# A change to a kernel

A Trainium2 kernel in Tile for eight cores. Each change is traced through the code before it is run; then its result is given, and at the end why.

## The inputs

From the reference program:

~~~python
D_MODEL = 2048
BATCH = 1
SEQ = 256
DEPTH = 1
MLSTM_WIDTH = D_MODEL // 2
MLSTM_HEADS = 4
MLSTM_V_DIM = MLSTM_WIDTH // MLSTM_HEADS
MLSTM_QK_DIM = MLSTM_V_DIM // 2
MLSTM_CHUNK = 64
CONV_WIDTH = 4
S5_WIDTH = D_MODEL - MLSTM_WIDTH
S5_GROUP = 16
S5_GROUPS = S5_WIDTH // S5_GROUP
S5_STATE = 64
DT_MIN = 1e-3
DT_MAX = 1e-1
D_MIX = MLSTM_WIDTH + S5_WIDTH
QK_COLS = 2 * MLSTM_HEADS * MLSTM_QK_DIM
V_COLS = MLSTM_HEADS * MLSTM_V_DIM
O_COLS = MLSTM_WIDTH
GATE_COLS = MLSTM_HEADS
IN_COLS = QK_COLS + V_COLS + O_COLS + 2 * GATE_COLS + S5_WIDTH
D_FF = ((8 * D_MODEL // 3 + 255) // 256) * 256
EPS = 1e-6
kernel_name = "macaron_mlstm_s5_hybrid"
~~~

The reference program's inputs, by name, type and shape, before any split over the cores:

~~~text
x: bfloat16 [1, 256, 2048]
ffn1_norm: bfloat16 [1, 2048]
ffn1_w1: bfloat16 [1, 2048, 5632]
ffn1_w3: bfloat16 [1, 2048, 5632]
ffn1_w2: bfloat16 [1, 5632, 2048]
mix_norm: bfloat16 [1, 2048]
w_in: bfloat16 [1, 2048, 4104]
conv_w: bfloat16 [1, 4, 1024]
conv_b: bfloat16 [1, 1024]
b_i: bfloat16 [1, 4]
b_f: bfloat16 [1, 4]
mlstm_norm: bfloat16 [1, 1024]
lam_re: bfloat16 [1, 64, 64]
lam_im: bfloat16 [1, 64, 64]
log_dt: bfloat16 [1, 64]
b_re: bfloat16 [1, 64, 64, 16]
b_im: bfloat16 [1, 64, 64, 16]
c_re: bfloat16 [1, 64, 16, 64]
c_im: bfloat16 [1, 64, 16, 64]
d_skip: bfloat16 [1, 64, 16]
w_glu: bfloat16 [1, 1024, 1024]
b_glu: bfloat16 [1, 1024]
w_out: bfloat16 [1, 2048, 2048]
ffn2_norm: bfloat16 [1, 2048]
ffn2_w1: bfloat16 [1, 2048, 5632]
ffn2_w3: bfloat16 [1, 2048, 5632]
ffn2_w2: bfloat16 [1, 5632, 2048]
final_norm: bfloat16 [2048]
~~~

## The kernel

This version passes the check below. Parts that the changes do not touch are left out, as marked.

~~~python
from concourse import mybir
import concourse.bass as bass
from concourse.masks import make_identity, make_upper_triangular
BF = mybir.dt.bfloat16
F32 = mybir.dt.float32
FP16 = mybir.dt.float16
G8 = [list(range(8))]
A8 = ("core_a", "core_b", "hbm")
H4 = ("core_a", "core_b")
ALU = mybir.AluOpType
AF = mybir.ActivationFunctionType
EPS = 1e-6
MAGIC = 12582912.0
DBG = False
def input_shard_spec():
    return {
        "ffn1_w1": (None, None, A8), "ffn1_w3": (None, None, A8), "ffn1_w2": (None, A8, None),
        "ffn2_w1": (None, None, A8), "ffn2_w3": (None, None, A8), "ffn2_w2": (None, A8, None),
        "b_i": (None, H4), "b_f": (None, H4), "mlstm_norm": (None, A8),
        "lam_re": (None, A8, None), "lam_im": (None, A8, None), "log_dt": (None, A8),
        "b_re": (None, A8, None, None), "b_im": (None, A8, None, None),
        "c_re": (None, A8, None, None), "c_im": (None, A8, None, None),
        "d_skip": (None, A8, None), "w_glu": (None, None, A8), "b_glu": (None, A8),
    }
def kernel(tc, ins, outs):
    nc = tc.nc
    out = outs[0]
    V, S, T, GP, SY = nc.vector, nc.scalar, nc.tensor, nc.gpsimd, nc.sync
    def dbg(name, ap, dt):
        if DBG:
            d = nc.dram_tensor("dbg_" + name, list(ap.shape), dt, kind="Internal")
            SY.dma_start(out=d.ap(), in_=ap)
    with tc.sbuf_pool(name="sb", bufs=1) as sb, tc.psum_pool(name="ps", bufs=1) as pp, \
            tc.manual_schedule(engines={mybir.EngineType.PE, mybir.EngineType.Activation, mybir.EngineType.DVE}):
        cnt = [0]
        def bank(i, shape, dt=F32):
            cnt[0] += 1
            return pp.tile(shape, dt, name=f"bk{i}_{cnt[0]}", tag=f"b{i}")
        def tl(name, shape, dt=F32, **kw):
            return sb.tile(shape, dt, name=name, **kw)
        def warm(n, b):
            pw_ = bank(b, [128, 512])
            for _ in range(n):
                T.matmul(pw_[:, 0:128], lhsT=onesb[:], rhs=onesb[:], start=True, stop=True)
        dep = mybir.DependencyInfo(mybir.DependencyClass.Sync, mybir.DependencyReason.DATA)
        chain = []
        def bulk(out_, in_, window=3, after=None):
            d = SY.dma_start(out=out_, in_=in_)
            if after is not None:
                tc.add_manual_dep(d.ins, after.ins.name, dep, reason="bulk load gate")
            if window and len(chain) >= window:
                tc.add_manual_dep(d.ins, chain[-window].ins.name, dep, reason="bulk load window")
            chain.append(d)
        xrow = tl("xrow", [128, 6272], BF, tag="wvo")[:, 0:4096].rearrange("p (a d) -> p a d", a=2)
        xv = ins["x"][0].rearrange("(a p) d -> p a d", p=128)
        for t in range(2):
            SY.dma_start(out=xrow[:, t, :], in_=xv[:, t, :])
        idb = tl("idb", [128, 128], BF)
        make_identity(nc, idb[:])
        nrow = tl("nrow", [64, 128], BF)
        for i, n in enumerate(("ffn1_norm", "mix_norm", "ffn2_norm", "final_norm")):
            ap = ins[n][:] if n == "final_norm" else ins[n][0]
            S.dma_start(out=nrow[16 * i:16 * i + 16, :], in_=ap.rearrange("(o p) -> o p", p=128))
        prow = tl("prow", [12, 128], BF)
        lam = tl("lam", [128, 3, 4], BF)
        bn = tl("bn", [128, 2, 4, 16], BF)
# ... lines 67 to 69 left out
        def small_loads():
            with nc.allow_non_contiguous_dma(reason="small parameter loads"):
                for i, n in enumerate(("lam_re", "lam_im")):
                    GP.dma_start(out=lam[:, i, :], in_=ins[n][0].rearrange("(j g) p -> (g p) j", g=2))
                for gm in range(2):
                    GP.dma_start(out=lam[64 * gm:64 * gm + 64, 2, :], in_=ins["log_dt"][0].rearrange("(j g) -> g j", g=2)[gm].partition_broadcast(64))
                for i, n in enumerate(("b_re", "b_im")):
                    GP.dma_start(out=bn[:, i], in_=ins[n][0].rearrange("(j g) p h -> (g p) j h", g=2))
                for i, n in enumerate(("c_re", "c_im")):
                    GP.dma_start(out=cn[:, i, 0, :], in_=ins[n][0].rearrange("g h p -> (g h) p"))
                GP.dma_start(out=prow[10:11, :], in_=ins["b_glu"][:, :])
                GP.dma_start(out=prow[11:12, :], in_=ins["d_skip"][:, :, :].rearrange("a g h -> a (g h)"))
                GP.dma_start(out=gb[:, 0:1], in_=ins["b_i"][0].partition_broadcast(128))
                GP.dma_start(out=gb[:, 1:2], in_=ins["b_f"][0].partition_broadcast(128))
                GP.dma_start(out=gnb[:], in_=ins["mlstm_norm"][0].partition_broadcast(128))
# ... lines 85 to 90 left out
        def dyn_small():
            SY.dma_start(out=xown, in_=ins["x"][0][bass.ds(pid * 32, 32), :])
            cw, cb = ins["conv_w"][0], ins["conv_b"][:, :]
            for i in range(2):
                SY.dma_start(out=prow[4 * i:4 + 4 * i, :], in_=cw[:, bass.ds(hd * 128 + 512 * i, 128)])
                SY.dma_start(out=prow[8 + i:9 + i, :], in_=cb[:, bass.ds(hd * 128 + 512 * i, 128)])
        def load_ffn(n, win, after=None, chunks=(0, 1, 2, 3)):
            w1 = ins[n + "_w1"][0].rearrange("(o p) c -> p o c", p=128)
            w3 = ins[n + "_w3"][0].rearrange("(o p) c -> p o c", p=128)
            w13 = []
            for c in chunks:
                w = tl(f"w13_{n}{c}", [128, 4, 1408], BF, tag=f"w13_{c}")
                o = slice(4 * c, 4 * c + 4)
                a_ = after if c == chunks[0] else None
                bulk(w[:, :, 0:704], w1[:, o, :], win, a_)
                bulk(w[:, :, 768:1408], w3[:, o, 0:640], win, a_)
                bulk(w[:, :, 704:768], w3[:, o, 640:704], win, a_)
                w13.append(w)
            return w13
        def load_w2(n):
            w2d = ins[n + "_w2"][0]
            w2 = []
            for c in range(4):
                w = tl(f"w2_{n}{c}", [128, 6, 512], BF, tag=f"w2_{c}")
                cs = slice(512 * c, 512 * c + 512)
                bulk(w[:, 0:5, :], w2d[0:640, cs].rearrange("(o p) c -> p o c", p=128))
                GP.memset(w[64:128, 5, :].bitcast(F32), 0.0)
                bulk(w[0:64, 5, :], w2d[640:704, cs])
                w2.append(w)
            return w2
        w13a = load_ffn("ffn1", 3)
        dyn_small()
        w2a = load_w2("ffn1")
        onesb = tl("onesb", [128, 128], BF)
        V.memset(onesb[:], 1.0)
        onesf = tl("onesf", [128, 128])
        V.memset(onesf[:], 1.0)
        idh = tl("idh", [128, 128], FP16)
        V.tensor_copy(out=idh[:], in_=idb[:])
        idf = tl("idf", [128, 128])
        V.tensor_copy(out=idf[:], in_=idb[:])
        epsc = tl("epsc", [128, 1])
        V.memset(epsc[:], EPS)
# ... lines 134 to 137 left out
        mask4 = tl("mask4", [128, 4])
        GP.memset(mask4[:], 0.0)
        for a in range(4):
            GP.memset(mask4[32 * a:32 * a + 32, a:a + 1], 1.0)
        triu = tl("triu", [128, 128])
        make_upper_triangular(nc, triu[:], val=1.0, diag=True)
        cmask = tl("cmask", [128, 128], BF)
        GP.memset(cmask[:], 0.0)
        GP.affine_select(out=cmask[:], in_=cmask[:], compare_op=ALU.is_ge, fill=1e30,
                         base=0, pattern=[[1, 128]], channel_multiplier=-1)
        cvi = tl("cvi", [128, 69], mybir.dt.int32)
        GP.iota(cvi[:, 0:64], pattern=[[4, 64]], base=0, channel_multiplier=0)
        GP.iota(cvi[:, 64:69], pattern=[[1, 5]], base=0, channel_multiplier=0)
        cvec = tl("cvec", [128, 69])
        pmask = tl("pmask", [128, 4, 2, 16], BF)
        GP.memset(pmask[:], 0.0)
        GP.memset(pmask[0:64, :, 0, :], 1.0)
        GP.memset(pmask[64:128, :, 1, :], 1.0)
        small_loads()
        Bd = tl("Bd", [128, 5120], BF, tag="Bd")[:].rearrange("p (e r w) -> p e r w", e=4, r=2)
        GP.memset(Bd.rearrange("p e r w -> p (e r w)").bitcast(F32), 0.0)
        Cz = tl("Cz", [128, 4, 2, 4, 32], BF)
        qkp = tl("qkp", [128, 2, 259], BF)
        GP.memset(qkp[:, :, 0:3], 0.0)
        vsb = tl("vsb", [128, 2, 258], BF)
        GP.memset(vsb[:, :, 256:258], 1.0)
        Xp = tl("Xp", [128, 2, 4, 64], BF)
        GP.memset(Xp[:, :, :, 0:1], 0.0)
        S.preload_act_table_set("natural_log_exp_and_others")
        ssq = tl("ssq", [128, 2])
        sqs = tl("sqs", [128, 2048], BF, tag="wk")
        sqs2 = tl("sqs2", [128, 2048], BF, tag="wu")
        lms = tl("lms", [128, 2])
        rst = tl("rst", [128, 2])
        xs = tl("xs", [128, 4096], FP16, tag="Bt")[:].rearrange("p (a d) -> p a d", a=2)
        pw = bank(5, [128, 512])
        for i in range(90):
            T.matmul(pw[:, 0:128], lhsT=onesb[:], rhs=onesb[:], start=True, stop=True)
        ssh = tl("ssh", [128, 2, 2])
        for t in range(2):
            S.activation(out=sqs[:, 0:1024], in_=xrow[:, t, 0:1024], func=AF.Square, accum_out=ssh[:, t, 0:1])
            V.scalar_tensor_tensor(out=sqs2[:, 0:1024], in0=xrow[:, t, 1024:2048], scalar=1.0, in1=xrow[:, t, 1024:2048], op0=ALU.mult, op1=ALU.mult, accum_out=ssh[:, t, 1:2])
            V.tensor_add(out=ssq[:, t:t + 1], in0=ssh[:, t, 0:1], in1=ssh[:, t, 1:2])
        for t in range(2):
            S.activation(out=lms[:, t:t + 1], in_=ssq[:, t:t + 1], func=AF.Ln, scale=1.0 / 2048, bias=epsc[:])
            S.activation(out=rst[:, t:t + 1], in_=lms[:, t:t + 1], func=AF.Exp, scale=-0.5)
            V.tensor_scalar(out=xs[:, t, 0:1024], in0=xrow[:, t, 0:1024], scalar1=rst[:, t:t + 1], scalar2=None, op0=ALU.mult)
            V.tensor_scalar(out=xs[:, t, 1024:2048], in0=xrow[:, t, 1024:2048], scalar1=rst[:, t:t + 1], scalar2=None, op0=ALU.mult)
        pcol = bank(7, [128, 64], BF)
        T.transpose(pcol[:], nrow[:], idb[0:64, 0:64])
        colv = tl("colv", [128, 76])
        V.tensor_copy(out=colv[:, 0:64], in_=pcol[:])
        res0 = tl("res0", [128, 16, 32], tag="x0")
        cbh = tl("cbh", [128, 3])
        def late_columns():
            pcol2 = bank(7, [128, 12], BF)
            T.transpose(pcol2[:], prow[:], idb[0:12, 0:12])
            V.tensor_copy(out=colv[:, 64:76], in_=pcol2[:])
            V.tensor_scalar(out=cbh[:], in0=colv[:, 72:75], scalar1=0.5, scalar2=None, op0=ALU.mult)
            pr = bank(6, [128, 16, 32], BF)
            for o in range(16):
                T.transpose(pr[:, o, :], xown[:, o * 128:(o + 1) * 128], idb[0:32, 0:32])
            V.tensor_copy(out=res0[:], in_=pr[:])
        xT = tl("xT", [128, 4096], FP16, tag="xT")[:].rearrange("p (o t) -> p o t", o=16)
        pxs = [bank(b, [128, 4, 256], FP16) for b in range(4)]
        for t in range(2):
            ts = slice(128 * t, 128 * t + 128)
            for b in range(4):
                for k in range(4):
                    T.transpose(pxs[b][:, k, ts], xs[:, t, (4 * b + k) * 128:(4 * b + k + 1) * 128], idh[:])
                if b % 2 == 0 or (t == 1 and b == 3):
                    V.tensor_tensor(out=xT[:, 4 * b:4 * b + 4, ts], in0=pxs[b][:, :, ts],
                                    in1=colv[:, 4 * b:4 * b + 4].unsqueeze(2).broadcast_to([128, 4, 128]), op=ALU.mult)
                else:
                    for k in range(4):
                        o = 4 * b + k
                        S.activation(out=xT[:, o, ts], in_=pxs[b][:, k, ts], func=AF.Copy, scale=colv[:, o:o + 1])
        wi = ins["w_in"][0].rearrange("(o p) c -> p o c", p=128)
        wu = tl("wu", [128, 2048], BF, tag="wu")[:].rearrange("p (o c) -> p o c", o=16)
        wq = tl("wq", [128, 2048], BF, tag="wq")[:].rearrange("p (o c) -> p o c", o=16)
        wk = tl("wk", [128, 2048], BF, tag="wk")[:].rearrange("p (o c) -> p o c", o=16)
        wvo = tl("wvo", [128, 6272], BF, tag="wvo")[:].rearrange("p (o c) -> p o c", o=16)
        for c in range(4):
            o = slice(4 * c, 4 * c + 4)
            bulk(wvo[:, o, 0:256], wi[:, o, bass.ds(hd * 256 + 1024, 256)])
            bulk(wvo[:, o, 256:384], wi[:, o, bass.ds(pid * 128 + 2048, 128)])
            with nc.allow_non_contiguous_dma(reason="gate columns"):
                bulk(wvo[:, o, 384:392], wi[:, o, 3072:3080])
            bulk(wu[:, o, :], wi[:, o, bass.ds(pid * 128 + 3080, 128)])
            bulk(wq[:, o, :], wi[:, o, bass.ds(hd * 128, 128)])
            bulk(wk[:, o, :], wi[:, o, bass.ds(hd * 128 + 512, 128)])
        wglu = tl("wglu", [128, 8, 128], BF)
        bulk(wglu[:], ins["w_glu"][0].rearrange("(o p) c -> p o c", p=128))
        state = {}
        gbf = tl("gbf", [128, 2])
        gnh = tl("gnh", [128, 128])
        def precompute_vec():
# ... lines 235 to 271 left out
            L = tl("L", [128, 2, 4, 5])
# ... lines 273 to 311 left out
            W = tl("W", [128, 2, 4, 4])
# ... lines 313 to 334 left out
        def precompute_pe():
            L = state["L"]
# ... lines 337 to 344 left out
            V.tensor_scalar(out=c0[:, 1, :], in0=ctm[:, 1, :], scalar1=-1.0, scalar2=None, op0=ALU.mult)
            state["c0"] = c0
            g1 = tl("g1", [128, 576], tag="t0")[:, 0:512].rearrange("p (a b c) -> p a b c", a=4, b=4, c=32)
            g2 = tl("g2", [128, 576], tag="t1")[:, 0:512].rearrange("p (a b c) -> p a b c", a=4, b=4, c=32)
            Lb = [L[:, i, :, 1:5].rearrange("p j e -> p e j").unsqueeze(3).broadcast_to([128, 4, 4, 32]) for i in range(2)]
            cb_ = [ctm[:, i, :].rearrange("p (j w) -> p j w", w=32).unsqueeze(1).broadcast_to([128, 4, 4, 32]) for i in range(2)]
            dst = [Cz[:, :, i] for i in range(2)]
            V.tensor_mul(out=g1[:], in0=Lb[0], in1=cb_[0])
            GP.tensor_mul(out=g2[:], in0=Lb[1], in1=cb_[1])
            V.tensor_sub(out=dst[0], in0=g1[:], in1=g2[:])
            g3 = tl("g3", [128, 576], tag="t2")[:, 0:512].rearrange("p (a b c) -> p a b c", a=4, b=4, c=32)
            g4 = tl("g4", [128, 576], tag="t3")[:, 0:512].rearrange("p (a b c) -> p a b c", a=4, b=4, c=32)
            nL = tl("nL", [128, 4, 5])
            V.tensor_scalar(out=nL[:], in0=L[:, 1], scalar1=-1.0, scalar2=None, op0=ALU.mult)
            nLb = nL[:, :, 1:5].rearrange("p j e -> p e j").unsqueeze(3).broadcast_to([128, 4, 4, 32])
            V.tensor_mul(out=g3[:], in0=nLb, in1=cb_[0])
            GP.tensor_mul(out=g4[:], in0=Lb[0], in1=cb_[1])
            V.tensor_sub(out=dst[1], in0=g3[:], in1=g4[:])
            dgw = tl("dgw", [128, 8, 128], BF)
            for j in range(8):
                GP.tensor_scalar(out=dgw[:, j, :], in0=idb[:], scalar1=colv[:, 64 + j:65 + j], scalar2=None, op0=ALU.mult)
            state["dgw"] = dgw
        def precompute_k():
            c0 = state["c0"]
            pk = bank(4, [128, 4, 128])
            for d in range(4):
                for j in range(4):
                    for ri in range(2):
                        T.matmul(pk[:, d, 32 * j:32 * j + 32], lhsT=Bd[:, d, ri, 128 * j:128 * j + 128],
                                 rhs=c0[:, ri, 32 * j:32 * j + 32], start=ri == 0, stop=ri == 1)
            Tm = tl("Tm", [128, 4, 128], BF)
            V.scalar_tensor_tensor(out=Tm[:, 0, :], in0=idf[:], scalar=colv[:, 75:76], in1=pk[:, 0, :], op0=ALU.mult, op1=ALU.add)
            S.activation(out=Tm[:, 1:4, :], in_=pk[:, 1:4, :], func=AF.Copy)
            state["Tm"] = Tm
        def precompute_bt(es):
            if not es[0]:
                state["Bt"] = tl("Bt", [128, 4096], BF, tag="Bt")[:].rearrange("p (e r j s) -> p e r j s", e=4, r=2, j=4)
            Bt = state["Bt"]
            for e in es:
                pb = bank(5 if e % 2 == 0 else 4, [128, 2, 4, 128], BF)
                for ri in range(2):
                    for j in range(4):
                        T.transpose(pb[:, ri, j, :], Bd[:, e, ri, 128 * j:128 * j + 128], idb[:])
                (S.copy if e % 2 else V.tensor_copy)(out=Bt[:, e], in_=pb[:])
        precompute_vec()
        def ffn_w13_chunk(psf, w, c, xr):
            if c < 3:
                for kk in range(4):
                    for f in range(6):
                        mm13(psf, w, c, kk, f, xr)
            else:
                for f in (5, 0, 1, 2, 3, 4):
                    for kk in range(4):
                        mm13(psf, w, c, kk, f, xr)
        def mm13(psf, w, c, kk, f, xr):
            k = 4 * c + kk
            x_ = xr(k)
            if f < 5:
                T.matmul(psf[f][:, 0, :], lhsT=w[:, kk, 128 * f:128 * f + 128], rhs=x_, start=k == 0, stop=k == 15, skip_group_check=True)
                T.matmul(psf[f][:, 1, :], lhsT=w[:, kk, 768 + 128 * f:896 + 128 * f], rhs=x_, start=False, stop=k == 15, skip_group_check=True)
            else:
                T.matmul(psf[5][:, 0, :], lhsT=w[:, kk, 640:768], rhs=x_, start=k == 0, stop=k == 15, skip_group_check=True)
        def ffn_act(psf, rb, n):
            g = tl("g_" + n, [128, 6, 256], BF, tag="g")
            V.memset(g[64:128, 5, :], 0.0)
            pend = []
            def finish():
                if pend:
                    pt, f, s, h3 = pend.pop()
                    V.tensor_mul(out=g[pt, f, :], in0=s[pt, :], in1=h3)
            for f in (5, 0, 1, 2, 3, 4):
                s = tl(f"s{n}{f}", [128, 256], tag="sact", bufs=2)
                pt = slice(0, 64) if f == 5 else slice(0, 128)
                h1 = psf[f][pt, 0, :]
                h3 = psf[5][64:128, 0, :] if f == 5 else psf[f][:, 1, :]
                if rb is None:
                    S.activation(out=s[pt, :], in_=h1, func=AF.Silu)
                else:
                    h = tl(f"h{n}{f}", [128, 576], tag=f"t{f % 3}")[:, 0:512].rearrange("p (a t) -> p a t", a=2)
                    if f == 5:
                        V.tensor_mul(out=h[0:64, 0, :], in0=h1, in1=rb[0:64, :])
                        V.tensor_mul(out=h[0:64, 1, :], in0=h3, in1=rb[64:128, :])
                    else:
                        V.tensor_mul(out=h, in0=psf[f][:], in1=rb[:].unsqueeze(1).broadcast_to([128, 2, 256]))
                    S.activation(out=s[pt, :], in_=h[pt, 0, :], func=AF.Silu)
                    h3 = h[pt, 1, :]
                finish()
                pend.append((pt, f, s, h3))
            finish()
            return g
        YB = ((6, 7), (0, 1), (2, 3), (4, 5))
        yst = {}
        def y_chunk(n, c, emit, scale, early=None):
            py = early[c] if early and c in early else [bank(YB[c][i], [128, 2, 256]) for i in range(2)]
            for dk in range(4):
                o = py[dk // 2][:, dk % 2, :]
                if early is None:
                    emit(o, c, dk)
                else:
                    if c not in early:
                        emit(o, c, dk, 0)
                    emit(o, c, dk, 1)
            ys = yst[n][:, 1024 * c:1024 * c + 1024].rearrange("p (s k t) -> p s k t", s=8, k=4)
            for i in range(2):
                o_ = ys[:, :, 2 * i:2 * i + 2, :].rearrange("p s k t -> p k s t")
                i_ = py[i][:].rearrange("p k (s t) -> p k s t", t=32)
                if i == 1 and c == 3:
                    V.tensor_scalar(out=o_[:, 0], in0=i_[:, 0], scalar1=scale, scalar2=None, op0=ALU.mult)
                    S.activation(out=o_[:, 1], in_=i_[:, 1], func=AF.Copy, scale=scale)
                elif i == 0:
                    V.tensor_scalar(out=o_, in0=i_, scalar1=scale, scalar2=None, op0=ALU.mult)
                else:
                    S.activation(out=o_, in_=i_, func=AF.Copy, scale=scale)
            return ys
# ... lines 459 to 462 left out
        class Exchange:
            def __init__(self, n, cc, sem0, res, gcol, do_ag):
                self.n, self.cc, self.sem0, self.res, self.gcol, self.do_ag = n, cc, sem0, res, gcol, do_ag
                self.rr = rrs
                self.xn = None
                self.inc = {}
                self.sq = {}
                if do_ag:
                    self.ag = ags
                    self.rall = tl(f"rall{n}", [128, 8, 32])
            def shared(self):
                return [self.rall[:]]
            def send(self, c, ys):
                self.inc[c] = self.cc.remote_dma_broadcast_einops(
                    self.rr[c], ys.rearrange("p s k t -> p s (k t)"), remote_sem=self.cc.sems[self.sem0 + c],
                    rearrange="R p S f -> S p R f")
            def reduce(self, c):
                n = self.n
                if c == 0:
                    self.xn = tl(f"xn{n}", [128, 16, 32], tag="x0" if n == "b" else "x1")
                self.cc.wait_inc(self.cc.sems[self.sem0 + c], self.inc[c], acquire=[self.rr[c]])
                psm = bank(6, [128, 4, 32])
                for r in range(8):
                    T.matmul(psm[:].rearrange("p k t -> p (k t)"), lhsT=idb[:], rhs=self.rr[c][:, r, :], start=r == 0, stop=r == 7)
                xn = self.xn[:, 4 * c:4 * c + 4, :]
                V.tensor_add(out=xn, in0=psm[:], in1=self.res()[:, 4 * c:4 * c + 4, :])
                if self.do_ag:
                    xg = tl(f"xg{n}{c}", [128, 4, 32], BF, tag=f"xg{c}")
                    self.lastx = V.tensor_tensor(out=xg[:], in0=xn, in1=colv[:, self.gcol + 4 * c:self.gcol + 4 * c + 4].unsqueeze(2).broadcast_to([128, 4, 32]), op=ALU.mult)
                    self.inc[4 + c] = self.cc.remote_dma_broadcast_einops(
                        self.ag[c].rearrange("p s k t -> p s (k t)"), xg[:].rearrange("p k t -> p (k t)"),
                        remote_sem=self.cc.sems[self.sem0 + 4 + c], repeat="R p f -> S p R f")
                sq = tl(f"sq{n}{c}", [128, 4, 32], BF, tag=f"sq{c}")
                S.activation(out=sq[:], in_=xn, func=AF.Square)
                self.sq[c] = sq
            def ss(self, cs):
                if 0 in cs:
                    self.pss = bank(7, [128, 32])
                for c in cs:
                    for k in range(4):
                        T.matmul(self.pss[:], lhsT=onesb[:], rhs=self.sq[c][:, k, :], start=c == 0 and k == 0, stop=c == 3 and k == 3)
                if 3 in cs:
                    n = self.n
                    lm = tl(f"lm{n}", [128, 32], tag="lm")
                    S.activation(out=lm[:], in_=self.pss[:], func=AF.Ln, scale=1.0 / 2048, bias=epsc[:])
                    self.r = tl(f"r{n}", [128, 32], tag="rown")
                    S.activation(out=self.r[:], in_=lm[:], func=AF.Exp, scale=-0.5)
                    if self.do_ag:
                        self.inc[8] = self.cc.remote_dma_broadcast_einops(
                            self.rall[:], self.r[:], remote_sem=self.cc.sems[self.sem0 + 8], repeat="R p f -> S p R f")
            def xr(self, c):
                self.cc.wait_inc(self.cc.sems[self.sem0 + 4 + c], self.inc[4 + c], acquire=[self.ag[c]])
            def rb(self):
                self.cc.wait_inc(self.cc.sems[self.sem0 + 8], self.inc[8], acquire=[self.rall[:]])
                return self.rall[:].rearrange("p r f -> p (r f)")
        yall = tl("yall", [128, 8, 256], BF)[:]
        rca = tl("rca", [128, 8, 1])
        ex1 = Exchange("a", None, 0, lambda: res0, 16, True)
        ex2 = Exchange("b", None, 10, lambda: ex1.xn, 32, True)
        ex3 = Exchange("c", None, 19, lambda: ex2.xn, 48, True)
        with tc.collective(replica_groups=G8, shared_outs=[rall_[:], agall[:], yall, rca[:]] + ex1.shared() + ex2.shared() + ex3.shared(), sems=28) as cc:
            ex1.cc = ex2.cc = ex3.cc = cc
            psf = [bank(i, [128, 2, 256]) for i in range(6)]
            for c in range(4):
                if c == 2:
                    late_columns()
                if c == 3:
                    precompute_pe()
                ffn_w13_chunk(psf, w13a[c], c, lambda k: xT[:, k, :])
            g = ffn_act(psf, None, "a")
            def emit_w2(w2, g):
                def f_(o, c, dk):
                    for f in (5, 0, 1, 2, 3, 4):
                        T.matmul(o, lhsT=w2[c][:, f, 128 * dk:128 * dk + 128], rhs=g[:, f, :], start=f == 5, stop=f == 4)
                return f_
            def exchange_y(n, ex, emit, scale, fill=None, early=None):
                yst[n] = tl("ys" + n, [128, 4096], BF, tag="xT")
                for c in range(3):
                    ex.send(c, y_chunk(n, c, emit, scale, early))
                ex.reduce(0)
                ex.send(3, y_chunk(n, 3, emit, scale, early))
                ex.reduce(1)
                if fill:
                    fill(0)
                ex.reduce(2)
                if fill:
                    fill(1)
            exchange_y("a", ex1, emit_w2(w2a, g), 0.5)
            wo = tl("wo", [128, 5120], BF, tag="Bd")[:, 0:4096].rearrange("p (i d) -> p i d", i=2)
            bulk(wo[:, 0, :], ins["w_out"][0][bass.ds(pid * 128, 128), :])
            bulk(wo[:, 1, :], ins["w_out"][0][bass.ds(pid * 128 + 1024, 128), :])
            uq = bank(0, [128, 2, 256])
            kg = bank(1, [128, 512])
            kk_ = kg[:, 0:256]
            pg = kg[:, 256:272].rearrange("p (t g) -> p t g", t=2)
            pv = [bank(2 + t, [128, 384]) for t in range(2)]
            state["xc"] = {}
            def xcopy(c):
                ex1.xr(c)
                xc = tl(f"xc{c}", [128, 1152], BF, tag=f"t{1 + c}")[:, 0:1024].rearrange("p (k t) -> p k t", k=4)
                state["last"] = V.tensor_copy(out=xc.rearrange("p k (s t) -> p k s t", t=32), in_=ex1.ag[c].rearrange("p s k t -> p s k t").rearrange("p s k t -> p k s t"))
                state["xc"][c] = xc
            def proj(c, what):
                xc = state["xc"][c]
                for w_ in what:
                    for kk in range(4):
                        k = 4 * c + kk
                        x_ = xc[:, kk, :]
                        if w_ == "u":
                            T.matmul(uq[:, 0, :], lhsT=wu[:, k, :], rhs=x_, start=k == 0, stop=k == 15, skip_group_check=True)
                        elif w_ == "q":
                            T.matmul(uq[:, 1, :], lhsT=wq[:, k, :], rhs=x_, start=False, stop=k == 15, skip_group_check=True)
                        elif w_ == "k":
                            T.matmul(kk_, lhsT=wk[:, k, :], rhs=x_, start=False, stop=k == 15, skip_group_check=True)
                        elif w_ == "g":
                            for t in range(2):
                                T.matmul(pg[:, t, :], lhsT=xc[:, kk, 128 * t:128 * t + 128], rhs=wvo[:, k, 384:392], start=k == 0 and t == 0, stop=k == 15,
                                         skip_group_check=True)
                        else:
                            t = int(w_)
                            T.matmul(pv[t][:], lhsT=xc[:, kk, 128 * t:128 * t + 128], rhs=wvo[:, k, 0:384], start=k == 0, stop=k == 15)
            S.preload_act_table_set("natural_log_exp_and_others")
            xcopy(0)
            proj(0, "ugq")
            ex1.reduce(3)
            proj(0, "k01")
            xcopy(1)
            precompute_k()
            ex1.ss((0, 1, 2, 3))
            proj(1, "ugqk01")
            xcopy(2)
            xcopy(3)
            w13b = load_ffn("ffn2", 3, state["last"], (0, 1))
            precompute_bt((0, 1, 2, 3))
            sm = bank(5, [128, 16])
            proj(2, "ugqk01")
            rbm = ex1.rb()
            for t in range(2):
                T.matmul(sm[:, t:t + 1], lhsT=rbm[0:1, 128 * t:128 * t + 128], rhs=onesf[0:1, 0:1], start=True, stop=True)
            rcol = tl("rcol", [128, 2])
            V.tensor_copy(out=rcol[:], in_=sm[:, 0:2])
            rcolh = tl("rcolh", [128, 2])
            V.tensor_scalar(out=rcolh[:], in0=rcol[:], scalar1=0.5, scalar2=None, op0=ALU.mult)
            proj(3, "ug")
            u_sb = tl("u_sb", [128, 4, 64], BF)
            V.tensor_tensor(out=u_sb[:], in0=uq[:, 0, :].rearrange("p (c s) -> p s c", s=4), in1=rbm.rearrange("p (c s) -> p s c", s=4), op=ALU.mult)
            gsel = tl("gsel", [128, 2, 8])
# ... lines 610 to 619 left out
            S.activation(out=l1[:], in_=ef[:], func=AF.Ln, bias=onesf[:, 0:1])
            S.preload_act_table_set("silu_and_others")
            V.tensor_scalar(out=lic[:], in0=gsel[:, :, bass.ds(vhd, 1)].rearrange("p a b -> p (a b)"), scalar1=gbf[:, 0:1], scalar2=None, op0=ALU.add)
            proj(3, "q")
            V.tensor_tensor(out=qkp[:, 0, 3:259], in0=uq[:, 1, :], in1=rbm, op=ALU.mult)
            lf = tl("lf", [128, 2])
            V.scalar_tensor_tensor(out=lf[:], in0=fc[:], scalar=0.0, in1=l1[:], op0=ALU.min, op1=ALU.subtract)
            pe_ = bank(4, [128, 2, 4, 64])
            Bt, Tm, dgw = state["Bt"], state["Tm"], state["dgw"]
            def emit_e(ri):
                for j in range(4):
                    for s in range(4):
                        T.matmul(pe_[:, ri, j, :], lhsT=Bt[:, 3 - s, ri, j, :], rhs=u_sb[:, s, :], start=s == 0, stop=s == 3)
            emit_e(0)
            emit_e(1)
            proj(3, "k")
            V.tensor_tensor(out=qkp[:, 1, 3:259], in0=kk_, in1=rbm, op=ALU.mult)
            T.matmul(sm[:, 2:3], lhsT=triu[:], rhs=lf[:, 0:1], start=True, stop=True)
            T.matmul(sm[:, 3:4], lhsT=triu[:], rhs=lf[:, 1:2], start=True, stop=False)
            T.matmul(sm[:, 3:4], lhsT=onesf[:], rhs=lf[:, 0:1], start=False, stop=True)
            sc, nsn, decay, rot = state["sc"], state["nsn"], state["decay"], state["rot"]
            cosb = sc[:, 0, :, 0:64].unsqueeze(1).broadcast_to([128, 2, 4, 64])
            sin_, nsin = sc[:, 1, :, 0:64], nsn[:]
            za = tl("za", [128, 1152], BF, tag="t0")[:, 0:512].rearrange("p (a b c) -> p a b c", a=2, b=4)
# ... lines 644 to 646 left out
            xb = zb.rearrange("p a b c -> p (a b c)")[:, 0:504].rearrange("p (a b c) -> p a b c", a=2, b=4)
            V.tensor_tensor(out=za[:], in0=pe_[:], in1=cosb, op=ALU.mult)
            Fc = tl("Fc", [128, 2])
            V.tensor_copy(out=Fc[:], in_=sm[:, 2:4])
            ac = tl("ac", [128, 2])
            V.tensor_sub(out=ac[:], in0=lic[:], in1=Fc[:])
            V.tensor_tensor(out=zb[:, 0], in0=pe_[:, 1], in1=sin_, op=ALU.mult)
            V.tensor_tensor(out=zb[:, 1], in0=pe_[:, 0], in1=nsin, op=ALU.mult)
            pa = bank(6, [1, 256])
            for t in range(2):
                T.matmul(pa[:, 128 * t:128 * t + 128], lhsT=ac[:, t:t + 1], rhs=idf[:], start=True, stop=True)
            pcv = bank(0, [128, 2, 256])
            for i in range(2):
                for j in range(4):
                    T.matmul(pcv[:, i, :], lhsT=dgw[:, 4 * i + j, :], rhs=qkp[:, i, j:j + 256], start=j == 0, stop=j == 3)
            pM = bank(1, [128, 384])
            T.matmul(pM[:, 0:128], lhsT=idb[:], rhs=cmask[:], start=True, stop=False, skip_group_check=True)
            T.matmul(pM[:, 256:384], lhsT=idb[:], rhs=cmask[:], start=False, stop=False, skip_group_check=True)
            mrow = tl("mrow", [1, 256])
            V.tensor_tensor_scan(out=mrow[:], data0=pa[:], data1=nrowc[:], initial=0.0, op0=ALU.max, op1=ALU.max)
# ... lines 667 to 735 left out
            for t in range(2):
                S.activation(out=tho[:, t, :], in_=pv[t][:, 256:384], func=AF.Tanh, scale=rcolh[:, t:t + 1])
            for t in range(2):
                V.scalar_tensor_tensor(out=og[:, t, :], in0=tho[:, t, :], scalar=1.0, in1=gnh[:], op0=ALU.add, op1=ALU.mult)
# ... lines 740 to 744 left out
                T.matmul(pz[:], lhsT=wglu[:, r, :], rhs=yall[:, r, :], start=r == 0, stop=r == 7)
            tz = tl("tz", [128, 576], tag="t2")[:, 0:256]
            S.activation(out=tz[:], in_=pz[:], func=AF.Tanh, scale=0.5, bias=cbh[:, 2:3])
            warm(6, 7)
            hm = tl("hm", [128, 2, 128], BF)
            pT = bank(5, [128, 256], BF)
            hT = tl("hT", [128, 2, 256], BF)
            for t in range(2):
                V.scalar_tensor_tensor(out=hm[:, t, :], in0=pN[t][:, bass.ds(vhalf * 128, 128)], scalar=fac[:, t:t + 1], in1=og[:, t, :], op0=ALU.mult, op1=ALU.mult)
                T.transpose(pT[:, 128 * t:128 * t + 128], hm[:, t, :], idb[:])
            V.tensor_copy(out=hT[:, 0, :], in_=pT[:])
            V.scalar_tensor_tensor(out=hT[:, 1, :], in0=tz[:], scalar=1.0, in1=yh[:], op0=ALU.add, op1=ALU.mult)
            warm(5, 7)
            def emit_wo(o, c, dk, i):
                D = 4 * c + dk
                T.matmul(o, lhsT=wo[:, i, 128 * D:128 * D + 128], rhs=hT[:, i, :], start=i == 0 and dk % 2 == 0, stop=i == 1, skip_group_check=True)
# ... lines 761 to 787 left out
            def ss_col(c):
                for k in range(4):
                    for a in range(4):
                        T.matmul(pfin[32 * a:32 * a + 32, :], lhsT=ex3.sq[c][:, k, :], rhs=onesb[:, 0:1], start=c == 0 and k == 0,
                                 stop=c == 3 and k == 3, tile_position=(0, 32 * a), skip_group_check=True)
            po = [bank(c, [128, 2, 4, 128], BF) for c in range(4)]
            def out_transpose(c):
                ex3.xr(c)
                for h in range(2):
                    for k in range(4):
                        for a in range(4):
                            T.transpose(po[c][32 * a:32 * a + 32, h, k, :], ex3.ag[c][:, 4 * h + a, k, :], idb[:], tile_position=(0, 32 * a))
# ... lines 800 to 817 left out
            def out_piece(c, h, eng):
                ds = slice(512 * c, 512 * c + 512)
                if eng is V:
                    V.tensor_scalar(out=osb[:, h, ds], in0=po[c][:, h].rearrange("p a b -> p (a b)"), scalar1=rsel[:, h:h + 1], scalar2=None, op0=ALU.mult)
                else:
                    S.activation(out=osb[:, h, ds], in_=po[c][:, h].rearrange("p a b -> p (a b)"), func=AF.Copy, scale=rsel[:, h:h + 1])
# ... lines 824 to 830 left out
~~~

## The check

Each version is built for the chip and then run in the instruction-level simulator with its race detector on. The run must end, and the outputs must be finite and agree with the reference within bounds. A version can fail by a data race, a semaphore race, a deadlock, NaN or inf, wrong values, a read of memory that it has not written, or a refusal by the build. The simulator fills memory that was never written with NaN and refuses most reads of bytes that still belong to an earlier tile. Tile gives a tile its slot at its first write; tiles of one tag take their slots in the order in which the code first writes them, while other ready work may be reordered; a deadlock over slots is found when the kernel is built. The race detector takes semaphore waits and drains, with what follows from them, as order. Queue order serves between TensorE's matmuls and transposes, except in the row-tile case below; on another engine it does not order a compute instruction's write after an earlier compute instruction's read, whatever the distance. It also counts as data races, when nothing orders them, two engines on one PSUM bank and 32-partition quadrant, reads included; two matmuls from different row tiles of one tiling mode into one bank and quadrant; and two Pool instructions in which different Q7 cores both read or both write the same 16 partitions, the cores being counted from each operand's start partition. A wait on an engine's compute instruction covers its earlier compute instructions. Most reads of SBUF or PSUM bytes last written under another tensor's name are refused, padding included.

## Change 1, to the kernel above

~~~diff
--- before.py
+++ after.py
@@ -54,11 +54,15 @@
         xrow = tl("xrow", [128, 6272], BF, tag="wvo")[:, 0:4096].rearrange("p (a d) -> p a d", a=2)
         xv = ins["x"][0].rearrange("(a p) d -> p a d", p=128)
         for t in range(2):
-            SY.dma_start(out=xrow[:, t, :], in_=xv[:, t, :])
+            for h in range(2):
+                SY.dma_start(out=xrow[:, t, 1024 * h:1024 * h + 1024], in_=xv[:, t, 1024 * h:1024 * h + 1024])
         idb = tl("idb", [128, 128], BF)
         make_identity(nc, idb[:])
-        nrow = tl("nrow", [64, 128], BF)
-        for i, n in enumerate(("ffn1_norm", "mix_norm", "ffn2_norm", "final_norm")):
+        S.preload_act_table_set("natural_log_exp_and_others")
+        nrow1 = tl("nrow1", [16, 128], BF)
+        S.dma_start(out=nrow1[:], in_=ins["ffn1_norm"][0].rearrange("(o p) -> o p", p=128))
+        nrow = tl("nrow", [48, 128], BF)
+        for i, n in enumerate(("mix_norm", "ffn2_norm", "final_norm")):
             ap = ins[n][:] if n == "final_norm" else ins[n][0]
             S.dma_start(out=nrow[16 * i:16 * i + 16, :], in_=ap.rearrange("(o p) -> o p", p=128))
         prow = tl("prow", [12, 128], BF)
@@ -100,11 +104,13 @@
             w13 = []
             for c in chunks:
                 w = tl(f"w13_{n}{c}", [128, 4, 1408], BF, tag=f"w13_{c}")
-                o = slice(4 * c, 4 * c + 4)
                 a_ = after if c == chunks[0] else None
-                bulk(w[:, :, 0:704], w1[:, o, :], win, a_)
-                bulk(w[:, :, 768:1408], w3[:, o, 0:640], win, a_)
-                bulk(w[:, :, 704:768], w3[:, o, 640:704], win, a_)
+                step = 2 if n == "ffn1" and c == 0 else 4
+                for q in range(0, 4, step):
+                    o, qs = slice(4 * c + q, 4 * c + q + step), slice(q, q + step)
+                    bulk(w[:, qs, 0:704], w1[:, o, :], win, a_)
+                    bulk(w[:, qs, 768:1408], w3[:, o, 0:640], win, a_)
+                    bulk(w[:, qs, 704:768], w3[:, o, 640:704], win, a_)
                 w13.append(w)
             return w13
         def load_w2(n):
@@ -125,8 +131,6 @@
         V.memset(onesb[:], 1.0)
         onesf = tl("onesf", [128, 128])
         V.memset(onesf[:], 1.0)
-        idh = tl("idh", [128, 128], FP16)
-        V.tensor_copy(out=idh[:], in_=idb[:])
         idf = tl("idf", [128, 128])
         V.tensor_copy(out=idf[:], in_=idb[:])
         epsc = tl("epsc", [128, 1])
@@ -163,16 +167,19 @@
         GP.memset(vsb[:, :, 256:258], 1.0)
         Xp = tl("Xp", [128, 2, 4, 64], BF)
         GP.memset(Xp[:, :, :, 0:1], 0.0)
-        S.preload_act_table_set("natural_log_exp_and_others")
         ssq = tl("ssq", [128, 2])
         sqs = tl("sqs", [128, 2048], BF, tag="wk")
         sqs2 = tl("sqs2", [128, 2048], BF, tag="wu")
         lms = tl("lms", [128, 2])
         rst = tl("rst", [128, 2])
-        xs = tl("xs", [128, 4096], FP16, tag="Bt")[:].rearrange("p (a d) -> p a d", a=2)
+        dg = tl("dg", [128, 2, 128], FP16)
         pw = bank(5, [128, 512])
-        for i in range(90):
+        for i in range(60):
             T.matmul(pw[:, 0:128], lhsT=onesb[:], rhs=onesb[:], start=True, stop=True)
+        pcol = bank(7, [128, 16], BF)
+        T.transpose(pcol[:], nrow1[:], idb[0:16, 0:16])
+        colv = tl("colv", [128, 76])
+        V.tensor_copy(out=colv[:, 0:16], in_=pcol[:])
         ssh = tl("ssh", [128, 2, 2])
         for t in range(2):
             S.activation(out=sqs[:, 0:1024], in_=xrow[:, t, 0:1024], func=AF.Square, accum_out=ssh[:, t, 0:1])
@@ -181,37 +188,33 @@
         for t in range(2):
             S.activation(out=lms[:, t:t + 1], in_=ssq[:, t:t + 1], func=AF.Ln, scale=1.0 / 2048, bias=epsc[:])
             S.activation(out=rst[:, t:t + 1], in_=lms[:, t:t + 1], func=AF.Exp, scale=-0.5)
-            V.tensor_scalar(out=xs[:, t, 0:1024], in0=xrow[:, t, 0:1024], scalar1=rst[:, t:t + 1], scalar2=None, op0=ALU.mult)
-            V.tensor_scalar(out=xs[:, t, 1024:2048], in0=xrow[:, t, 1024:2048], scalar1=rst[:, t:t + 1], scalar2=None, op0=ALU.mult)
-        pcol = bank(7, [128, 64], BF)
-        T.transpose(pcol[:], nrow[:], idb[0:64, 0:64])
-        colv = tl("colv", [128, 76])
-        V.tensor_copy(out=colv[:, 0:64], in_=pcol[:])
+            V.tensor_scalar(out=dg[:, t, :], in0=idf[:], scalar1=rst[:, t:t + 1], scalar2=None, op0=ALU.mult)
         res0 = tl("res0", [128, 16, 32], tag="x0")
         cbh = tl("cbh", [128, 3])
         def late_columns():
-            pcol2 = bank(7, [128, 12], BF)
-            T.transpose(pcol2[:], prow[:], idb[0:12, 0:12])
-            V.tensor_copy(out=colv[:, 64:76], in_=pcol2[:])
+            pcol2 = bank(7, [128, 60], BF)
+            T.transpose(pcol2[:, 0:48], nrow[:], idb[0:48, 0:48])
+            T.transpose(pcol2[:, 48:60], prow[:], idb[0:12, 0:12])
+            V.tensor_copy(out=colv[:, 16:76], in_=pcol2[:])
             V.tensor_scalar(out=cbh[:], in0=colv[:, 72:75], scalar1=0.5, scalar2=None, op0=ALU.mult)
             pr = bank(6, [128, 16, 32], BF)
             for o in range(16):
                 T.transpose(pr[:, o, :], xown[:, o * 128:(o + 1) * 128], idb[0:32, 0:32])
             V.tensor_copy(out=res0[:], in_=pr[:])
         xT = tl("xT", [128, 4096], FP16, tag="xT")[:].rearrange("p (o t) -> p o t", o=16)
-        pxs = [bank(b, [128, 4, 256], FP16) for b in range(4)]
         for t in range(2):
             ts = slice(128 * t, 128 * t + 128)
             for b in range(4):
+                px = bank(4 * t + b, [128, 4, 128])
                 for k in range(4):
-                    T.transpose(pxs[b][:, k, ts], xs[:, t, (4 * b + k) * 128:(4 * b + k + 1) * 128], idh[:])
+                    T.matmul(px[:, k, :], lhsT=xrow[:, t, (4 * b + k) * 128:(4 * b + k + 1) * 128], rhs=dg[:, t, :], start=True, stop=True)
                 if b % 2 == 0 or (t == 1 and b == 3):
-                    V.tensor_tensor(out=xT[:, 4 * b:4 * b + 4, ts], in0=pxs[b][:, :, ts],
+                    V.tensor_tensor(out=xT[:, 4 * b:4 * b + 4, ts], in0=px[:],
                                     in1=colv[:, 4 * b:4 * b + 4].unsqueeze(2).broadcast_to([128, 4, 128]), op=ALU.mult)
                 else:
                     for k in range(4):
                         o = 4 * b + k
-                        S.activation(out=xT[:, o, ts], in_=pxs[b][:, k, ts], func=AF.Copy, scale=colv[:, o:o + 1])
+                        S.activation(out=xT[:, o, ts], in_=px[:, k, :], func=AF.Copy, scale=colv[:, o:o + 1])
         wi = ins["w_in"][0].rearrange("(o p) c -> p o c", p=128)
         wu = tl("wu", [128, 2048], BF, tag="wu")[:].rearrange("p (o c) -> p o c", o=16)
         wq = tl("wq", [128, 2048], BF, tag="wq")[:].rearrange("p (o c) -> p o c", o=16)
@@ -351,7 +354,6 @@
             dst = [Cz[:, :, i] for i in range(2)]
             V.tensor_mul(out=g1[:], in0=Lb[0], in1=cb_[0])
             GP.tensor_mul(out=g2[:], in0=Lb[1], in1=cb_[1])
-            V.tensor_sub(out=dst[0], in0=g1[:], in1=g2[:])
             g3 = tl("g3", [128, 576], tag="t2")[:, 0:512].rearrange("p (a b c) -> p a b c", a=4, b=4, c=32)
             g4 = tl("g4", [128, 576], tag="t3")[:, 0:512].rearrange("p (a b c) -> p a b c", a=4, b=4, c=32)
             nL = tl("nL", [128, 4, 5])
@@ -359,11 +361,14 @@
             nLb = nL[:, :, 1:5].rearrange("p j e -> p e j").unsqueeze(3).broadcast_to([128, 4, 4, 32])
             V.tensor_mul(out=g3[:], in0=nLb, in1=cb_[0])
             GP.tensor_mul(out=g4[:], in0=Lb[0], in1=cb_[1])
-            V.tensor_sub(out=dst[1], in0=g3[:], in1=g4[:])
+            state["cz"] = ((dst[0], g1, g2), (dst[1], g3, g4))
             dgw = tl("dgw", [128, 8, 128], BF)
             for j in range(8):
                 GP.tensor_scalar(out=dgw[:, j, :], in0=idb[:], scalar1=colv[:, 64 + j:65 + j], scalar2=None, op0=ALU.mult)
             state["dgw"] = dgw
+        def cz_finish():
+            for d_, a_, b_ in state["cz"]:
+                V.tensor_sub(out=d_, in0=a_[:], in1=b_[:])
         def precompute_k():
             c0 = state["c0"]
             pk = bank(4, [128, 4, 128])
@@ -376,16 +381,16 @@
             V.scalar_tensor_tensor(out=Tm[:, 0, :], in0=idf[:], scalar=colv[:, 75:76], in1=pk[:, 0, :], op0=ALU.mult, op1=ALU.add)
             S.activation(out=Tm[:, 1:4, :], in_=pk[:, 1:4, :], func=AF.Copy)
             state["Tm"] = Tm
-        def precompute_bt(es):
-            if not es[0]:
-                state["Bt"] = tl("Bt", [128, 4096], BF, tag="Bt")[:].rearrange("p (e r j s) -> p e r j s", e=4, r=2, j=4)
-            Bt = state["Bt"]
-            for e in es:
-                pb = bank(5 if e % 2 == 0 else 4, [128, 2, 4, 128], BF)
+        def precompute_bt():
+            Bt = tl("Bt", [128, 4, 2, 128], BF)
+            pb = bank(5, [128, 8, 128], BF)
+            for e in range(4):
                 for ri in range(2):
                     for j in range(4):
-                        T.transpose(pb[:, ri, j, :], Bd[:, e, ri, 128 * j:128 * j + 128], idb[:])
-                (S.copy if e % 2 else V.tensor_copy)(out=Bt[:, e], in_=pb[:])
+                        T.transpose(pb[32 * j:32 * j + 32, 2 * e + ri, :], Bd[:, e, ri, 160 * j:160 * j + 32], idb[:], tile_position=(0, 32 * j))
+            V.tensor_copy(out=Bt[:, 0:2], in_=pb[:, 0:4, :].rearrange("p (e r) s -> p e r s", r=2))
+            S.copy(out=Bt[:, 2:4], in_=pb[:, 4:8, :].rearrange("p (e r) s -> p e r s", r=2))
+            state["Bt"] = Bt
         precompute_vec()
         def ffn_w13_chunk(psf, w, c, xr):
             if c < 3:
@@ -436,11 +441,11 @@
         yst = {}
         def y_chunk(n, c, emit, scale, early=None):
             py = early[c] if early and c in early else [bank(YB[c][i], [128, 2, 256]) for i in range(2)]
+            if early is None:
+                emit(py, c)
             for dk in range(4):
                 o = py[dk // 2][:, dk % 2, :]
-                if early is None:
-                    emit(o, c, dk)
-                else:
+                if early is not None:
                     if c not in early:
                         emit(o, c, dk, 0)
                     emit(o, c, dk, 1)
@@ -531,23 +536,32 @@
                 ffn_w13_chunk(psf, w13a[c], c, lambda k: xT[:, k, :])
             g = ffn_act(psf, None, "a")
             def emit_w2(w2, g):
-                def f_(o, c, dk):
-                    for f in (5, 0, 1, 2, 3, 4):
-                        T.matmul(o, lhsT=w2[c][:, f, 128 * dk:128 * dk + 128], rhs=g[:, f, :], start=f == 5, stop=f == 4)
+                def f_(py, c):
+                    fs = (5, 0, 1, 2, 3, 4)
+                    order = [(f, dk) for f in fs for dk in range(4)] if c == 0 else [(f, dk) for dk in range(4) for f in fs]
+                    for f, dk in order:
+                        T.matmul(py[dk // 2][:, dk % 2, :], lhsT=w2[c][:, f, 128 * dk:128 * dk + 128], rhs=g[:, f, :],
+                                 start=f == 5 and dk % 2 == 0, stop=f == 4, skip_group_check=True)
                 return f_
             def exchange_y(n, ex, emit, scale, fill=None, early=None):
                 yst[n] = tl("ys" + n, [128, 4096], BF, tag="xT")
-                for c in range(3):
+                lag = 2 if early is None else 3
+                for c in range(4):
+                    if c >= lag:
+                        ex.reduce(c - lag)
+                        if fill:
+                            fill(c - lag)
                     ex.send(c, y_chunk(n, c, emit, scale, early))
-                ex.reduce(0)
-                ex.send(3, y_chunk(n, 3, emit, scale, early))
-                ex.reduce(1)
-                if fill:
-                    fill(0)
-                ex.reduce(2)
-                if fill:
-                    fill(1)
-            exchange_y("a", ex1, emit_w2(w2a, g), 0.5)
+                for c in range(4 - lag, 3):
+                    ex.reduce(c)
+            state["xc"] = {}
+            def xcopy(c):
+                ex1.xr(c)
+                xc = tl(f"xc{c}", [128, 1152], BF, tag=f"t{1 + c}")[:, 0:1024].rearrange("p (k t) -> p k t", k=4)
+                state["last"] = V.tensor_copy(out=xc.rearrange("p k (s t) -> p k s t", t=32), in_=ex1.ag[c].rearrange("p s k t -> p k s t"))
+                state["xc"][c] = xc
+            cz_finish()
+            exchange_y("a", ex1, emit_w2(w2a, g), 0.5, lambda c: xcopy(0) if c == 1 else None)
             wo = tl("wo", [128, 5120], BF, tag="Bd")[:, 0:4096].rearrange("p (i d) -> p i d", i=2)
             bulk(wo[:, 0, :], ins["w_out"][0][bass.ds(pid * 128, 128), :])
             bulk(wo[:, 1, :], ins["w_out"][0][bass.ds(pid * 128 + 1024, 128), :])
@@ -556,12 +570,6 @@
             kk_ = kg[:, 0:256]
             pg = kg[:, 256:272].rearrange("p (t g) -> p t g", t=2)
             pv = [bank(2 + t, [128, 384]) for t in range(2)]
-            state["xc"] = {}
-            def xcopy(c):
-                ex1.xr(c)
-                xc = tl(f"xc{c}", [128, 1152], BF, tag=f"t{1 + c}")[:, 0:1024].rearrange("p (k t) -> p k t", k=4)
-                state["last"] = V.tensor_copy(out=xc.rearrange("p k (s t) -> p k s t", t=32), in_=ex1.ag[c].rearrange("p s k t -> p s k t").rearrange("p s k t -> p k s t"))
-                state["xc"][c] = xc
             def proj(c, what):
                 xc = state["xc"][c]
                 for w_ in what:
@@ -582,18 +590,17 @@
                             t = int(w_)
                             T.matmul(pv[t][:], lhsT=xc[:, kk, 128 * t:128 * t + 128], rhs=wvo[:, k, 0:384], start=k == 0, stop=k == 15)
             S.preload_act_table_set("natural_log_exp_and_others")
-            xcopy(0)
+            xcopy(1)
             proj(0, "ugq")
             ex1.reduce(3)
             proj(0, "k01")
-            xcopy(1)
             precompute_k()
             ex1.ss((0, 1, 2, 3))
             proj(1, "ugqk01")
             xcopy(2)
             xcopy(3)
             w13b = load_ffn("ffn2", 3, state["last"], (0, 1))
-            precompute_bt((0, 1, 2, 3))
+            precompute_bt()
             sm = bank(5, [128, 16])
             proj(2, "ugqk01")
             rbm = ex1.rb()
@@ -627,16 +634,16 @@
             pe_ = bank(4, [128, 2, 4, 64])
             Bt, Tm, dgw = state["Bt"], state["Tm"], state["dgw"]
             def emit_e(ri):
-                for j in range(4):
-                    for s in range(4):
-                        T.matmul(pe_[:, ri, j, :], lhsT=Bt[:, 3 - s, ri, j, :], rhs=u_sb[:, s, :], start=s == 0, stop=s == 3)
+                for s in range(4):
+                    for j in range(4):
+                        T.matmul(pe_[:, ri, j, :], lhsT=Bt[32 * j:32 * j + 32, 3 - s, ri, :], rhs=u_sb[32 * j:32 * j + 32, s, :],
+                                 start=ri == 0 and s == 0 and j == 0, stop=s == 3, tile_position=(32 * j, 0), skip_group_check=True)
             emit_e(0)
             emit_e(1)
-            proj(3, "k")
-            V.tensor_tensor(out=qkp[:, 1, 3:259], in0=kk_, in1=rbm, op=ALU.mult)
             T.matmul(sm[:, 2:3], lhsT=triu[:], rhs=lf[:, 0:1], start=True, stop=True)
             T.matmul(sm[:, 3:4], lhsT=triu[:], rhs=lf[:, 1:2], start=True, stop=False)
             T.matmul(sm[:, 3:4], lhsT=onesf[:], rhs=lf[:, 0:1], start=False, stop=True)
+            proj(3, "k")
             sc, nsn, decay, rot = state["sc"], state["nsn"], state["decay"], state["rot"]
             cosb = sc[:, 0, :, 0:64].unsqueeze(1).broadcast_to([128, 2, 4, 64])
             sin_, nsin = sc[:, 1, :, 0:64], nsn[:]
@@ -650,6 +657,7 @@
             V.tensor_copy(out=Fc[:], in_=sm[:, 2:4])
             ac = tl("ac", [128, 2])
             V.tensor_sub(out=ac[:], in0=lic[:], in1=Fc[:])
+            V.tensor_tensor(out=qkp[:, 1, 3:259], in0=kk_, in1=rbm, op=ALU.mult)
             V.tensor_tensor(out=zb[:, 0], in0=pe_[:, 1], in1=sin_, op=ALU.mult)
             V.tensor_tensor(out=zb[:, 1], in0=pe_[:, 0], in1=nsin, op=ALU.mult)
             pa = bank(6, [1, 256])
@@ -745,7 +753,6 @@
                 T.matmul(pz[:], lhsT=wglu[:, r, :], rhs=yall[:, r, :], start=r == 0, stop=r == 7)
             tz = tl("tz", [128, 576], tag="t2")[:, 0:256]
             S.activation(out=tz[:], in_=pz[:], func=AF.Tanh, scale=0.5, bias=cbh[:, 2:3])
-            warm(6, 7)
             hm = tl("hm", [128, 2, 128], BF)
             pT = bank(5, [128, 256], BF)
             hT = tl("hT", [128, 2, 256], BF)
~~~

### Trace

1. The hunks in the diff's order.
 - xrow: four loads of 1024 columns.
 - `nrow` becomes `nrow1` [16,128] and `nrow` [48,128]; the activation preload moves up.
 - `load_ffn`: chunk 0 of ffn1 is loaded in two halves.
 - `idh` and `xs` go; `dg` [128,2,128] FP16 arrives; warm-up falls to 60; `pcol` is [128,16] in bank 7.
 - `late_columns`: 60 columns in bank 7.
 - xT: matmuls against `dg` into banks 4t+b.
 - `Cz` subtractions move to `cz_finish`.
 - `precompute_bt`: `Bt` [128,4,2,128] under its own tag, `pb` in bank 5, column tiles.
 - `y_chunk`/`emit_w2`: new signature, order and start flags.
 - `exchange_y`: lag; `xcopy(0)` moves inside it.
 - `emit_e`: K=32 row tiles into bank 4.
 - `proj(3,"k")` and the `qkp[:,1]` write move; `warm(6, 7)` goes.

2. xrow: h=0 covers 0:1024 and h=1 covers 1024:2048, for t=0 and t=1. All 4096 columns are written under the name xrow before the squares and matmuls. In `load_ffn`, q=0 gives source blocks 0:2 and slots 0:2; q=2 gives 2:4 and 2:4. Chunk 1 has step 4, giving 4:8 and 0:4. Coverage is complete, and each load is in the chain with window 3. Closed.

3. Columns of colv: `pcol` fills 0:16 from ffn1_norm. In `late_columns`, `T.transpose(pcol2[:, 0:48], nrow[:]...)` and `pcol2[:, 48:60]` fill 60 bf16 columns, copied to 16:76. The order mix, ffn2, final gives bases 16, 32, 48, the gcols used. The second transpose starts at byte 96, a 4-byte boundary, with an even count, and bf16 transposes never accumulate. The xT loop reads only colv 0:16. Nothing printed reads 16:76 before `late_columns` at c==2; `precompute_vec` is partly left out.

4. xT: is `T.matmul(px[:, k, :], lhsT=xrow..., rhs=dg[:, t, :], start=True...)` right? The result is xrow block transposed times diag(rst), the scaled transpose. Four outputs of 128 fp32 make 2048 bytes, one bank. Each start clears bits only, and each region receives one matmul, so earlier data stays. For t=0, b=0 uses bank 0; for t=1, b=1 uses bank 5 after `pw`; t=1, b=3 uses bank 7 after `pcol` is copied. The `psf` tiles in banks 0 to 5 come later in code order. `dg` is written by V from `idf`, which is written earlier. bf16 against FP16 matches the operand pair of the ffn1 matmuls. V and S read px with one tensor input from PSUM each. Closed.

5. Cz: g1 to g4 hold tags t0 to t3 until `cz_finish()`. It runs after `ffn_act(psf, None, "a")`, whose rb-None branch makes no `t` tile. `xcopy(0)` takes t1 afterwards, when g2 has been read. No cycle of slots appears. The left-out part of `precompute_pe` is not judged.

6. `emit_w2`: c=0 runs (5,0) start, (5,1) no start, (5,2) start, (5,3) no start, then f=0. Bank 6 holds dk 0 and 1. The start of (5,0) clears the bank's bits, so (5,1) overwrites its own columns; f=0 adds to both. Bank 7 is the same with dk 2 and 3. For c=1, dk=0 runs all six f, then dk=1 f=5 has no start. Its columns' bits were cleared by dk=0's start and untouched since, so it overwrites. dk=2 starts the other bank. Sums are right.

7. `exchange_y("a")`: lag=2. c=0: send 0. c=1: send 1. c=2: reduce 0, then fill(0) does nothing, send 2. c=3: reduce 1, fill(1) runs `xcopy(0)`, send 3. Then reduce 2. Can `xcopy(0)` block for ever? It needs every core's reduce(0) broadcast, which needs every send(0); both precede the wait on all cores. No cycle. The xc0 read of `ag[0]` follows `ex1.xr(0)`. With early given, lag is 3: c=3 does reduce 0 and fill(0), then reduce 1 and 2, and fill(1) is no longer called. Whether a call passes both fill and early lies in the left-out lines, so no finding is drawn.

8. `precompute_bt`: `pb` is 8×128 bf16, 2048 bytes, bank 5. For j=0 the source is columns 0:32 and the output partitions 0:32; j=3 takes 480:512 into 96:128, with `tile_position=(0, 96)`. Bd's inner width is 640, so the indices fit. The old window 128j:128j+128 contains 160j:160j+32; which columns are nonzero is set by left-out lines. Column tiles write disjoint quadrants, which the Trainium skill's PSUM page permits in one bank. V and S both read `pb`; the same-bank pair of engines within one tensor is serialized by the framework. Closed.

9. `emit_e`: `pe_ = bank(4, [128, 2, 4, 64])` is 2×4×64×4 = 2048 bytes, one bank. First trips:
 - ri=0,s=0,j=0: lhsT `Bt[0:32,3,0,:]`, rhs `u_sb[0:32,0,:]`, `tile_position=(0,0)`, output bytes 0:256 of all 128 partitions, start true.
 - j=1: rows 32:64, position (32,0), bytes 256:512 of all 128 partitions.
 - Middle, s=2,j=2: rows 64:96, bytes 512:768.
 - Last, ri=1,s=3,j=3: rows 96:128, bytes 1792:2048.

 The operands are legal: starting partitions match the row positions, and M is 128 columns at column tile 0. The start flag on the first alone clears the bank's bits, so on values alone the sums would come out.

10. What orders j=0 against j=1? Both write bank 4 in quadrants 0 to 3, from row tiles 0 and 32 of one 32-row mode. Their bytes are disjoint, but the check counts bank and quadrant. They are adjacent on TensorE; the loop contains no other engine's instruction and no wait. Both `Bt` and `u_sb` are ready before the loop, so waits on them can only stand before it. The framework leaves two TensorE instructions to queue order. The Trainium skill's "PSUM — Partial Sum Buffer" says that row tiles may not access one bank at the same time, that software must synchronize them, and that such writes were measured to raise the collision error at four or more fp32 columns. Here there are 64. The old `emit_e` used full 128-row operands, so every pair was of one row tile. This is a data race on every schedule, repeated at each change of j: 32 matmuls, each next to one from another row tile.

11. The remainder: `proj(3, "k")` fills `kk_` in bank 1 before the moved `qkp[:, 1, 3:259]` write reads it. That read precedes `pM = bank(1...)` and the convolution on `qkp[:, i, ...]`. The `sm` matmuls need only `lf` and `triu`. Removing `warm(6, 7)` removes no consumed value. `xs` leaving tag Bt and the smaller `Bt` do not suggest growth. Closed.

12. Weighing: the steps before `emit_e` hold on their printed lines. The dropped fill(1) is open on unseen lines and would come later. The unordered row-tile writes into bank 4 are certain wherever `emit_e(0)` runs. The forecast is a data race of the PSUM bank kind, met first there.

Verdict before the run: it fails with a data race (chance of passing: 4 in 100).

### Result

The version failed with a data race.

~~~text
concourse.bass_interp.WorkerRaceCondition: Worker process crashed during simulation: 2 (exit code 1), 3 (exit code 1), 5 (exit code 1), 6 (exit code 1), 7 (exit code 1), 8 (exit code 1)
Worker 2 raised bass_rust.PsumBankConflict: PSUM bank conflict (core 1): PE WRITE(bk4_40_1189) and the earlier PE WRITE(bk4_40_1189) both use PSUM bank 6, partitions 0-31, and nothing orders them: the earlier instruction is PE instruction #1198 and engine PE is only synchronized with PE instructions through #1172. PSUM collision: two Tensor Engine matmuls from different row tiles (stationary operands at SBUF partitions 0 and 32, tiling mode 32x128) write the same PSUM bank quadrant (partitions 0-127 and 0-127) without ordering. The PE array runs different row tiles of one tiling mode concurren [cut]
Prior Instruction I-1190 :  PE Matmult out=[dt.float32@bk4_40_1189_set:[[512, 128], [1, 64]]] in=[dt.bfloat16@u_sb_1166_set:[[256, 32], [1, 64]], dt.bfloat16@Bt_1082_set+768:[[1024, 32], [1, 128]]] start_tensor_calc=True stop_tensor_calc=False tile_size=(32, 128) tile_position=(0, 0) ldweights=False  layer=timed_kernel
Current Instruction I-1191 :  PE Matmult out=[dt.float32@bk4_40_1189_set+64:[[512, 128], [1, 64]]] in=[dt.bfloat16@u_sb_1166_set+8192:[[256, 32], [1, 64]], dt.bfloat16@Bt_1082_set+33536:[[1024, 32], [1, 128]]] start_tensor_calc=False stop_tensor_calc=False tile_size=(32, 128) tile_position=(32, 0) ldweights=False  layer=timed_kernel
Prior Instruction Traceback:
File "kernel.py", line 641, in kernel
emit_e(0)
File "kernel.py", line 639, in emit_e
T.matmul(pe_[:, ri, j, :], lhsT=Bt[32 * j:32 * j + 32, 3 - s, ri, :], rhs=u_sb[32 * j:32 * j + 32, s, :],
~~~

## Trying a fix

Steps 9 and 10 found this. I-1190 and I-1191 are the j=0 and j=1 matmuls of `emit_e(0)`: stationary partitions 0 and 32, mode 32x128, one `bk4` tile, PSUM bank 6. PE is synchronized only through #1172, before #1198. The message is cut at "concurren".

~~~diff
--- before.py
+++ after.py
@@ -632,11 +632,11 @@
             lf = tl("lf", [128, 2])
             V.scalar_tensor_tensor(out=lf[:], in0=fc[:], scalar=0.0, in1=l1[:], op0=ALU.min, op1=ALU.subtract)
-            pe_ = bank(4, [128, 2, 4, 64])
+            pe_ = [bank(b, [128, 2, 64]) for b in (4, 0, 6, 7)]
             Bt, Tm, dgw = state["Bt"], state["Tm"], state["dgw"]
             def emit_e(ri):
                 for s in range(4):
                     for j in range(4):
-                        T.matmul(pe_[:, ri, j, :], lhsT=Bt[32 * j:32 * j + 32, 3 - s, ri, :], rhs=u_sb[32 * j:32 * j + 32, s, :],
-                                 start=ri == 0 and s == 0 and j == 0, stop=s == 3, tile_position=(32 * j, 0), skip_group_check=True)
+                        T.matmul(pe_[j][:, ri, :], lhsT=Bt[32 * j:32 * j + 32, 3 - s, ri, :], rhs=u_sb[32 * j:32 * j + 32, s, :],
+                                 start=ri == 0 and s == 0, stop=s == 3, tile_position=(32 * j, 0), skip_group_check=True)
             emit_e(0)
             emit_e(1)
@@ -653,5 +653,6 @@
             xa = tl("xa", [128, 1152], BF, tag="t3")[:, 0:504].rearrange("p (a b c) -> p a b c", a=2, b=4)
             xb = zb.rearrange("p a b c -> p (a b c)")[:, 0:504].rearrange("p (a b c) -> p a b c", a=2, b=4)
-            V.tensor_tensor(out=za[:], in0=pe_[:], in1=cosb, op=ALU.mult)
+            for j in range(4):
+                V.tensor_tensor(out=za[:, :, j, :], in0=pe_[j][:], in1=sc[:, 0, j, 0:64].unsqueeze(1).broadcast_to([128, 2, 64]), op=ALU.mult)
             Fc = tl("Fc", [128, 2])
             V.tensor_copy(out=Fc[:], in_=sm[:, 2:4])
@@ -659,6 +660,7 @@
             V.tensor_sub(out=ac[:], in0=lic[:], in1=Fc[:])
             V.tensor_tensor(out=qkp[:, 1, 3:259], in0=kk_, in1=rbm, op=ALU.mult)
-            V.tensor_tensor(out=zb[:, 0], in0=pe_[:, 1], in1=sin_, op=ALU.mult)
-            V.tensor_tensor(out=zb[:, 1], in0=pe_[:, 0], in1=nsin, op=ALU.mult)
+            for j in range(4):
+                V.tensor_tensor(out=zb[:, 0, j, :], in0=pe_[j][:, 1, :], in1=sin_[:, j, :], op=ALU.mult)
+                V.tensor_tensor(out=zb[:, 1, j, :], in0=pe_[j][:, 0, :], in1=nsin[:, j, :], op=ALU.mult)
             pa = bank(6, [1, 256])
             for t in range(2):
~~~

Each row tile gets its own bank, and each bank its own first start, so no two row tiles meet in one. The printed users of tags b0, b6 and b7 are read before `emit_e`; `pcv` and `pa` follow the z reads, so no slot cycle shows. Left-out lines might read `pe_` whole or hold a bank, and the dropped `fill(1)` might surface. These unseen lines are the main risk; a pass is more likely than not. Chance of passing: 73 in 100.

The patched version passed the check.

The run confirms that the race is gone and that neither the unseen lines nor the altered `fill` calls, which the forecast named as risks, made the check fail; a chip run was not made. The patch cures the fault and keeps the K=32 row tiles. It gives up some slack: tags b0, b6 and b7 are also occupied, so `pcv` and `pa` wait for the z reads, and three Vector instructions become twelve. No other printed place shows the slip.

## Why change 1 failed

The deciding rule is on the Trainium skill's PSUM page: different row tiles may not access one bank at the same time, and software must keep them apart. Disjoint columns and queue order do not serve there. Before the change, full-height operands put every matmul of `emit_e` in one row tile.

A chip would be harmed too: that page measured error 1004 for such writes at four or more fp32 columns, and here there are 64. This kernel on a chip: not run.

The trace in hindsight. Step 10 decided it, with the operands and byte ranges from step 9. Its count of 32 matmuls, each beside one of another row tile, holds. The "bank 4" of the trace is tag b4, not the physical bank number in the message.

One statement in step 11 is false: the `sm` matmuls do not need only `lf` and `triu`, since the third has `lhsT=onesf[:]`. `onesf` is written long before, so the slip did not bear on the verdict.

Step 8 left the nonzero columns of `Bd` to unseen lines, and step 5 left part of `precompute_pe`. Step 7 left open whether a call passes both fill and early. The patched version leaves the `Bd` windows and `exchange_y` as the change made them and passed, so these doubts did not become failures under this check.

To carry over. When full-height matmuls are split into shorter ones at different row positions, K=32 or another height, check whether outputs of different row tiles share a PSUM bank and quadrant with nothing that orders the two writes. For row tiles of one tiling mode, disjoint columns and TensorE queue order do not make them safe.
